# A change to a kernel

A Trainium2 kernel in raw Bass. Each change is traced through the code before it is run; then its result is given, and at the end why.

## The inputs

From the reference program:

~~~python
D_MODEL = 1024
BATCH = 1
SEQ = 128
DEPTH = 2
DEC_BATCH = 1
DEC_SEQ = 512
PAST_LEN = 128
GRID_W = 64
HEAD_DIM = 64
GQA_HEADS = 8
GQA_KV_HEADS = 2
GQA_GROUP = GQA_HEADS // GQA_KV_HEADS
GLA_HEADS = 4
GLA_DK = 64
GLA_DV = 128
GLA_RANK = 16
GLA_TAU = 16.0
GLA_CHUNK = 64
DIFF_HEADS = 4
DIFF_DV = 2 * HEAD_DIM
N_BRANCH = 3
BRANCH_W = 512
FFN_HIDDEN = ((8 * D_MODEL + 3 * 256 - 1) // (3 * 256)) * 256
ROPE_THETA = 10000.0
Q_BLOCK = 128
EPS = 1e-6
SPLIT_SIZES = (
    GQA_HEADS * HEAD_DIM, GQA_KV_HEADS * HEAD_DIM, GQA_KV_HEADS * HEAD_DIM,
    GLA_HEADS * GLA_DK, GLA_HEADS * GLA_DK, GLA_HEADS * GLA_DV, 2 * GLA_RANK, GLA_HEADS * GLA_DV,
    DIFF_HEADS * 2 * HEAD_DIM, DIFF_HEADS * 2 * HEAD_DIM, DIFF_HEADS * DIFF_DV,
    N_BRANCH * D_MODEL,
)
N_IN = sum(SPLIT_SIZES)
kernel_name = 'hybrid_diffusion_gqa_gla_diffattn_step'
~~~

The reference program's inputs, by name, type and shape:

~~~text
x_prompt: float32 [1, 128, 1024]
x_sample: float32 [1, 512, 1024]
c: float32 [1, 1024]
cache_gqa_k: float32 [1, 2, 128, 2, 64]
cache_gqa_v: float32 [1, 2, 128, 2, 64]
state_gla: float32 [1, 2, 2, 4, 64, 128]
cache_diff_k: float32 [1, 2, 128, 4, 2, 64]
cache_diff_v: float32 [1, 2, 128, 4, 128]
c_ctx: float32 [1024]
w_mod: float32 [2, 1024, 6144]
b_mod: float32 [2, 6144]
norm1: float32 [2, 1024]
norm2: float32 [2, 1024]
w_in: float32 [2, 1024, 6944]
gqa_q_norm: float32 [2, 64]
gqa_k_norm: float32 [2, 64]
gla_alpha_up: float32 [2, 2, 16, 256]
gla_alpha_bias: float32 [2, 2, 256]
gla_out_norm: float32 [2, 128]
diff_q_norm: float32 [2, 64]
diff_k_norm: float32 [2, 64]
diff_lambda: float32 [2, 4, 64]
diff_sub_norm: float32 [2, 128]
w_branch: float32 [2, 3, 512, 1024]
w_out: float32 [2, 1024, 1024]
w_ffn_in: float32 [2, 1024, 5632]
w_ffn_out: float32 [2, 2816, 1024]
~~~

## The kernel

This version passes the check below. Parts that the changes do not touch are left out, as marked.

~~~python
import math
from contextlib import ExitStack, contextmanager
import numpy as np
import concourse.bass as bass
from concourse import mybir
F32 = mybir.dt.float32
F32R = mybir.dt.float32r
I32 = mybir.dt.int32
ACT = mybir.ActivationFunctionType
ALU = mybir.AluOpType
AX = mybir.AxisListType
ds = bass.ds
P = 128
D = 1024
KT = D // P
DEPTH = 2
SEQ, DEC, PAST = 128, 512, 128
TT = (SEQ + DEC) // P
# ... lines 19 to 24 stand in the diff
RANK = 16
TAU = 16.0
CH = 64
NCH = T // CH
# ... lines 29 to 32 left out
W256 = 256
# ... lines 34 to 36 left out
K_ID, K_ONE, K_LAM = 0, 128, 258
# ... lines 38 to 44 left out
        self.sem, self.base, self.local = sem, 0, 0
    def step(self, ins, by=1):
        ins.then_inc(self.sem, by)
        self.local += by
        return self.sem, self.base + self.local
# ... lines 50 to 65 left out
    step = buf.ap[-1][0]
# ... lines 67 to 73 left out
class Stages:
    def __init__(self, nc, ctx):
        self.nc, self.ctx, self.sems = nc, ctx, {}
        at = self.at
# ... lines 78 to 85 left out
        def place(name, shape):
            t = at(name, shape, small[0])
            small[0] += -(-4 * int(np.prod(shape[1:])) // 32) * 32
            return t
        self.cst = place("cst", [P, K_COLS])
# ... lines 91 to 93 left out
        self.mod = place("mod", [P, 48, 2])
        self.aff = place("aff", [P, 2, KT, 2])
        self.nw = place("nw", [P, DEPTH, 2, KT])
        self.nlam = place("nlam", [P, DEPTH, 4])
# ... lines 98 to 100 left out
        self.sml = place("sml", [P, 160])
# ... lines 102 to 106 left out
        self.mrow = at("mrow", [P, 4, 512], 77824 + 8192)
# ... lines 108 to 138 left out
        self.g_sq = place("g_sq", [P, 2, P])
        self.rq = at("rq", [P, 8, TT, P], x1)
        self.glr = at("glr", [P, TT, BW], x1 + 20480)
        self.kv = at("kv", [P, 11, TT + 1, P], x0)
        a = x0 + 33792
        self.r_sq = at("r_sq", [P, 2 * T], a)
        self.r_t = at("r_t", [P, 2 * T], a + 5120)
        self.r_c = at("r_c", [P, 4, TT, HD], a + 10240)
# ... lines 147 to 157 stand in the diff
        self.gate = at("gate", [P, 2, T], x1 + 20480)
        self.gy = at("gy", [P, 2, T], x1 + 25600)
        n = x1 + 10240
        self.n_x = at("n_x", [P, 4, T], n)
        self.n_sq = at("n_sq", [P, 3, T], n + 10240)
        self.n_st = place("n_st", [P, 16])
        self.gH = at("gH", [P, 12, T], x0, F32R)
        self.gL = at("gL", [P, 12, T], x0 + 30720, F32R)
# ... lines 166 to 168 left out
        self.ps = ctx.enter_context(nc.psum_tensor("ps", [P, 8, 512], F32))
    def at(self, name, shape, offset, dt=F32):
        return self.nc.alloc_sbuf_tensor_at(name, shape, dt, offset=16512 + offset)
    def sem(self, name):
        if name not in self.sems:
            self.sems[name] = self.ctx.enter_context(self.nc.semaphore(name))
        return self.sems[name]
# ... lines 176 to 184 left out
def halves(ap):
    return ap.rearrange("p (h c) -> p h c", h=2)
def high_part(nc, m, act, slot, loaded, used=None):
# ... lines 188 to 207 left out
def next_low(engine, m, eng, nxt, to=None):
# ... lines 209 to 211 left out
def took_loads(sp, m, by=16):
    for slot in range(2):
# ... lines 214 to 216 left out
def load_out(sp, m, w, L, s, k0, nk, cols, slot, sem):
    src = w[ds(L, 1), k0 * P:(k0 + nk) * P, ds(s * cols, cols)].rearrange("a (k p) c -> p (a k) c", p=P)
# ... lines 219 to 231 left out
def transposed_tile(nc, m, slot, col, cols, nk, aH, aL, k0, pair, ks=None):
# ... lines 233 to 253 left out
def mod_slab(nc, pe, m, s, loaded, bank, at=None):
    pe.wait_ge(m.sem(f"mod_loaded{s % 4}"), 16 * loaded)
    return mod_groups(nc, m, m.modw[s % 4], bank, (s % 2) * W256 if at is None else at)
# ... lines 257 to 264 left out
def turn_mod(nc, m, n, bank, at=0):
    for t in range(n):
        last = nc.tensor.matmul(m.ps[:, bank, at + 2 * t:at + 2 * t + 2], m.mrow[:, t // 4, (t % 4) * P:(t % 4 + 1) * P],
                                m.sel[:, :], start=True, stop=True)
    return last
def add_mod_bias(nc, m, L, bank, t, n, at=0):
# ... lines 271 to 273 left out
def affine(nc, m, dve, order, L, n):
    first = (8, 32)[n]
    done = order.step(nc.vector.tensor_scalar(m.aff[:, n, :, :], m.mod[:, first:first + KT, :], 1.0, None, ALU.add))
# ... lines 277 to 281 left out
        last = nc.tensor.matmul(m.ps[:, bank + col // 512, col % 512:col % 512 + P],
                                m.n_st[:, 5 + n:6 + n].broadcast_to([P, P]), m.cst[:, K_ID:K_ID + P],
                                start=True, stop=True)
# ... lines 285 to 287 left out
        ins = engine.tensor_scalar(seg, seg, m.aff[:, which, k, c:c + 1], m.mod[:, (0, 24)[which] + k, c:c + 1],
                                   ALU.mult, ALU.add)
    return ins
def gla(nc, m, d, L, nxt):
    units = [(hp, dr) for hp in range(2) for dr in range(2)]
    def ds_at(idx, rows=slice(0, P)):
        tt, half = idx // 2, idx % 2
# ... lines 295 to 301 left out
                        sp.wait_ge(m.sem("slab_used"), 4 * u - 3 + j)
                    load_mod(sp, m, d, L, 8 + 4 * u + j)
                if u:
                    sp.wait_ge(m.sem("o_done"), 5 * u)
# ... lines 306 to 348 left out
                act.wait_ge(m.sem("slab_used"), 4 * u + 4)
# ... lines 350 to 379 left out
                    mod_slab(nc, pe, m, j, u + 1, 4 + j // 2).then_inc(m.sem("slab_used"), 1)
# ... lines 381 to 385 left out
                def scores(tt):
                    a = 5 * u + tt
                    if a >= 1:
                        pe.wait_ge(m.sem("a_masked"), a)
                    for hh in range(2):
                        h = slice(64 * hh, 64 * hh + 64)
                        last = nc.tensor.matmul(m.ps[:, 6 + hh, 0:P], tok(m.g_ki[h, :], tt),
                                                tok(m.g_qd[h, :], tt), start=True, stop=True)
                    last.then_inc(m.sem("a_done"), 1)
# ... lines 395 to 398 left out
                    pe.wait_ge(m.sem("mod_copied"), u)
# ... lines 400 to 422 left out
                    last.then_inc(m.sem("o_done"), 1)
                mod_slab(nc, pe, m, 3, u + 1, 5).then_inc(m.sem("slab_used"), 1)
# ... lines 425 to 436 left out
            def inverse(hp):
                return order.step(nc.vector.reciprocal(m.g_st[:, 40 + 10 * hp:50 + 10 * hp],
                                                       m.g_st[:, 20 + 10 * hp:30 + 10 * hp]))
# ... lines 440 to 477 left out
                    dve.wait_ge(m.sem("o_done"), 5 * u)
# ... lines 479 to 508 left out
                        dve.wait_ge(m.sem("o_done"), a - 1)
# ... lines 510 to 515 left out
                add_mod_bias(nc, m, L, 2, 16 + 8 * u, 8).then_inc(m.sem("mod_copied"), 1)
# ... lines 517 to 530 left out
                    dve.wait_ge(m.sem("o_done"), a + 1)
# ... lines 532 to 538 left out
            dve.wait_ge(m.sem("mod_copied"), 4)
# ... lines 540 to 546 left out
def project_attention(nc, m, d, L):
# ... lines 548 to 550 left out
    def place(s):
        if s < 4:
            return m.rq[:, 2 * s:2 * s + 2, :, :]
        b = {4: 8, 5: 0, 6: 2, 7: 4, 8: 6}[s]
        return m.kv[:, b:b + 2, 0:TT, :]
# ... lines 556 to 564 left out
    with m.block() as block:
# ... lines 566 to 595 left out
        def _(act):
# ... lines 597 to 608 left out
            def high(s):
# ... lines 610 to 612 left out
            for s in range(n):
# ... lines 614 to 622 left out
                            act.wait_ge(m.sem("turned"), turn + 1)
# ... lines 624 to 630 left out
                if s in normed:
# ... lines 632 to 637 left out
                                         ).then_inc(m.sem("squares"), 1)
# ... lines 639 to 641 left out
                    nc.scalar.activation(m.r_st[:, 1, 0:10 * nb], m.r_st[:, 0, 0:10 * nb], ACT.Sqrt, scale=1.0 / HD,
                                         bias=m.cst[:, K_LAM + 4:K_LAM + 5]).then_inc(m.sem("head_std"), 1)
                    q += 1
        @block.vector
        def _(dve):
# ... lines 647 to 649 left out
            for s, (_, kind) in enumerate(slabs):
# ... lines 651 to 656 left out
                dve.wait_ge(m.sem("squares"), q + 1)
# ... lines 658 to 664 left out
                marks = []
# ... lines 666 to 682 left out
                for b in range(nb):
                    xb = x[:, b, :, :].rearrange("p t (g u f) -> p (t g) u f", u=2, f=16)
                    tb = m.r_t[:, b * T:(b + 1) * T].rearrange("p (g u f) -> p g u f", u=2, f=16)[:, :, ::-1, :]
                    ins = nc.vector.tensor_tensor(xb, xb, tb, ALU.add)
                    if s == 4 or b == 0:
                        done = order.step(ins)
                if s == 4:
                    dve.wait_ge(*done)
                    for h in range(2):
                        ins = nc.vector.tensor_copy(m.kv[:, 10, 0:TT, (1 - h) * HD:(2 - h) * HD],
# ... lines 693 to 697 left out
        def _(pe):
            turn = 0
            for s in range(n):
                pe.wait_ge(m.sem("low_ready"), s + 1)
                for tt in range(TT):
# ... lines 703 to 706 left out
                    for after, buf, b, tiles, _ in turns[s]:
                        if after == tt:
                            pe.wait_ge(m.sem("normed"), s - 1)
                            if tiles > TT:
                                pe.wait_ge(m.sem("caches"), 6 * 16)
# ... lines 712 to 745 stand in the diff
            if more:
                for j in range(8):
                    if j >= 4:
                        sp.wait_ge(m.sem("slab_used"), j - 3)
                    load_mod(sp, m, d, L + 1, j)
            for j in range(2):
                next_load(sp, m, nxt, j, *(("slab_used", 8) if more else ()))
# ... lines 753 to 970 stand in the diff
                dve.wait_ge(*done)
                order.step(affine(nc, m, dve, order, L + 1, 0))
def merge(nc, m, d, L, nxt):
    rows = [m.rq[:, b, :, :] for b in range(4)] + \
           [m.glr[:, :, b * P:(b + 1) * P] for b in range(4)] + [m.rq[:, 4 + b, :, :] for b in range(4)]
    pairs = KT // 2
    with m.block() as block:
        @block.sync
        def _(sp):
            took_loads(sp, m)
            def loads(dp, first=0):
                for i in range(first, 3):
                    for kind in range(2):
                        sp.wait_ge(m.sem("low_ready"), dp * 6 + 2 * i + kind + 1)
                        load_merge(sp, m, d, L, dp, i, kind, m.sem(f"slab_loaded{kind}"))
# ... lines 986 to 992 left out
        def _(act):
            act.sem_inc(m.sem("gates_ready"), 2)
            act.sem_inc(m.sem("high_ready"), 1)
            nc.scalar.activation(m.sml[:, 20:40], m.sml[:, 0:20], ACT.Sqrt, scale=1.0 / P,
                                 bias=m.cst[:, K_LAM + 4:K_LAM + 5]).then_inc(m.sem("o_std"), 1)
            def high(dp, s):
                slot = s % 2
                act.wait_ge(m.sem(f"slab_loaded{slot}"), dp * 48 + 16 * (s // 2 + 1))
                act.wait_ge(m.sem("tile_done"), dp * 12 + 2 * s + 2)
# ... lines 1002 to 1008 stand in the diff
                if t == 8:
                    high(0, 1)
            def split(ks):
                for k in ks:
                    act.wait_ge(m.sem("mixed"), 4 * (k // 2 + 1))
                    nc.scalar.activation(m.hH[:, k, :], m.mix[:, k, :], ACT.Copy).then_inc(m.sem("mix_high"), 1)
            def round_(dp, first, last):
# ... lines 1016 to 1034 left out
        def _(dve):
            order = Signal(m.sem("dve_order"))
            dve.sem_inc(m.sem("low_ready"), 3)
            dve.sem_inc(m.sem("gated"), 2)
# ... lines 1039 to 1041 left out
            def low(dp, s):
                slot = s % 2
                n = SLAB if slot == 0 else 1024
                dve.wait_ge(m.sem("high_ready"), dp * 6 + s + 1)
                nc.vector.tensor_tensor(m.wL[:, slot, 0:n], m.raw[:, slot, 0:n], m.wH[:, slot, 0:n].bitcast(F32),
                                        ALU.subtract).then_inc(m.sem("low_ready"), 1)
# ... lines 1048 to 1055 stand in the diff
                    nc.vector.tensor_tensor(o, o, inv, ALU.mult).then_inc(m.sem("o_normed"), 1)
                if t == 8:
                    low(0, 1)
            def split(ks):
# ... lines 1060 to 1063 left out
            def round_(dp, first, last):
                for i in range(3):
# ... lines 1066 to 1072 left out
                    for c in range(2):
# ... lines 1074 to 1077 left out
                        nc.vector.tensor_tensor(halves(y), halves(m.gate[:, c, :]), m.ps[:, 4 + 2 * c:6 + 2 * c, 0:HALF],
                                                ALU.mult).then_inc(m.sem("gated"), 1)
                        dve.wait_ge(m.sem("gated"), dp * 6 + 2 * i + c + 1 + 2)
                        if i:
                            nc.vector.tensor_tensor(mix, mix, y, ALU.add).then_inc(m.sem("mixed"), 1)
                            dve.wait_ge(m.sem("mixed"), dp * 4 + 2 * i + c - 1)
            round_(0, True, False)
            for dp in range(1, pairs - 1):
                round_(dp, False, False)
            round_(pairs - 1, False, True)
            split((6, 7))
        @block.tensor
# ... lines 1090 to 1097 stand in the diff
                b = 2 * (2 + t % 2)
                for tt in range(CTX):
                    c = (tt % 2) * P + CH * (tt // 2)
                    nc.tensor.transpose(m.ps[:, b + tt // 2, c:c + P], rows[t][:, tt, :], m.cst[:, K_ID:K_ID + P])
                for h in range(2):
                    r = slice(CH * h, CH * h + CH)
                    c = 256 * (1 - h)
# ... lines 1105 to 1111 stand in the diff
            pe.wait_ge(m.sem("turned_low"), 12)
            def round_(dp, first):
                for i in range(3):
                    if not (first and i == 0):
                        pe.wait_ge(m.sem("low_ready"), dp * 6 + 2 * i + 3)
                        for c in range(2):
                            pe.wait_ge(m.sem("gates_ready"), dp * 6 + 2 * i + c + 1)
                            transposed_tile(nc, m, 0, c * P, W256, KT, m.hH, m.hL, 0, c).then_inc(m.sem("tile_done"), 1)
                    pe.wait_ge(m.sem("low_ready"), dp * 6 + 2 * i + 4)
                    for c in range(2):
                        pe.wait_ge(m.sem("gated"), dp * 6 + 2 * i + c + 1)
                        transposed_tile(nc, m, 1, c * P, W256, 4, m.oH, m.oL, 4 * i, 2 + c).then_inc(m.sem("tile_done"), 1)
# ... lines 1124 to 1126 left out
def add_gated(nc, m, k, gate_col, pair, signal):
    x = m.xT[:, ds(k, 1), :].rearrange("p a t -> p (a t)")
    src = psum_segments(m.ps, pair)
    for c, seg in enumerate(segments(x)):
        g = m.mod[:, ds(k + gate_col, 1), c:c + 1].rearrange("p a b -> p (a b)")
        ins = nc.vector.scalar_tensor_tensor(out=seg, in0=src[c], scalar=g, in1=seg, op0=ALU.mult, op1=ALU.add)
# ... lines 1133 to 1153 left out
def tile_count(slab):
    kind, _, _, s = slab
    return {OUT: 2, IN: 2, BACK: 1, COLS: 1 if s == 4 else 2, ROWS: TT}[kind]
def slab_size(slab):
    kind, _, nk, _ = slab
    return nk * (P if kind == BACK else W256)
def load_slab(sp, m, d, L, n, slab, sem):
    kind, f0, nk, s = slab
    to = m.slot_raw[n % 3][:, 0:slab_size(slab)].rearrange("p (k c) -> p k c", k=nk)
# ... lines 1163 to 1213 left out
def copy_gla_tile(nc, m, act, slab, c, t, done):
    kind, _, _, s = slab
    act.wait_ge(m.sem("tile_done"), done)
    if kind == ROWS:
        dst = m.lv if s < 2 else m.lg
# ... lines 1219 to 1223 left out
def head(nc, m, d):
    slabs = gla_slabs()
    N = len(slabs)
    at_load = loads_of(slabs)
    order8 = [0, 4, 1, 5, 2, 6, 3, 7]
    first = [sum(tile_count(x) for x in slabs[:n]) for n in range(N)]
# ... lines 1230 to 1238 left out
                    sp.wait_ge(m.sem("slab_used"), q - 4)
# ... lines 1240 to 1298 left out
                act.wait_ge(m.sem("slab_used"), 2 * p + 2)
# ... lines 1300 to 1394 left out
                    mod_groups(nc, m, m.head_w[q % 5], 6, part * W256).then_inc(m.sem("slab_used"), 1)
# ... lines 1396 to 1420 left out
def tail(nc, m, d, L):
    more = L + 1 < DEPTH
    slabs = tail_slabs(more)
    N = len(slabs)
# ... lines 1425 to 1650 left out
                last.then_inc(m.sem("turned"), 1)
# ... lines 1652 to 1654 left out
                dve.wait_ge(m.sem("turned"), tt + 1)
# ... lines 1656 to 1672 left out
        for L in range(DEPTH):
# ... lines 1674 to 1701 left out
    for half, pos in enumerate((t // 64, t % 64)):
# ... lines 1703 to 1725 left out
~~~

## The check

Each version is built for the chip and then run in the instruction-level simulator with its race detector on. The run must end, and the outputs must be finite and agree with the reference within bounds. A version can fail by a data race, a semaphore race, a deadlock, NaN or inf, wrong values, a read of memory that it has not written, or a refusal by the build. The simulator fills memory that was never written with NaN and refuses most reads of bytes that still belong to an earlier tile.

## Change 1, to the kernel above

~~~diff
--- before.py
+++ after.py
@@ -19,6 +19,7 @@
 CTX = TT - 1
 HALF = 320
 TILE_AT = [0, 128, 384, 512, 256]
+POS = [0, 1, 3, 4, 2]
 T = 2 * HALF
 HD = 64
 BW = 512
@@ -147,11 +148,11 @@
         self.r_s = at("r_s", [P, 4, TT, HD], a + 15360)
         self.r_tab = at("r_tab", [P, 2, TT, HD], a + 20480)
         self.r_st = at("r_st", [P, 4, 20], a + 23040)
-        self.e = at("e", [P, 4, T], a)
-        self.eT = at("eT", [P, 2, TT, P], a + 10240)
-        self.a_st = at("a_st", [P, 32, 8], a + 15360)
-        self.o_sq = at("o_sq", [P, 2, 2, P], a + 16384)
-        self.a_q = at("a_q", [P, 4, 16], a + 18432)
+        self.e = at("e", [P, 3, 2 * T], a)
+        self.eT = at("eT", [P, 2, 10, P], a + 15360)
+        self.a_st = at("a_st", [P, 40, 8], a + 25600)
+        self.o_sq = at("o_sq", [P, P], a + 26880)
+        self.a_q = at("a_q", [P, 4, 16], a + 27392)
         self.oH = at("oH", [P, 12, T], x0, F32R)
         self.oL = at("oL", [P, 12, T], x0 + 30720, F32R)
         self.mix = at("mix", [P, KT, T], x1)
@@ -712,34 +713,64 @@
                             if turn:
                                 pe.wait_ge(m.sem("turned_copied"), turn)
                             for t in range(tiles):
-                                last = nc.tensor.transpose(m.ps[:, 6 + t // 4, (t % 4) * P:(t % 4 + 1) * P],
+                                to = POS[t] if turn < 4 else t
+                                last = nc.tensor.transpose(m.ps[:, 6 + to // 4, (to % 4) * P:(to % 4 + 1) * P],
                                                            buf[:, b, t, :], m.cst[:, K_ID:K_ID + P])
                             last.then_inc(m.sem("turned"), 1)
                             turn += 1
+KEYS = [[0, 1, 2, 3, TT], [TT, 0, 1, 2, 3]]
 def attention(nc, m, d, L, nxt):
-    def gqa(qt, h):
-        return (qt, h // 2, h % 2, 8 if h // 4 == h % 2 else 10, 9, h // 4 * HD, (h % 2) * HD, None)
-    def quad(j):
-        return (CTX, 2 * j, None, None, None, None, None, "gqa" if j < 2 else "diff")
-    items = []
+    more = L + 1 < DEPTH
+    steps = []
     for qt in range(CTX):
-        items += [(qt, 4 + h, mp, h, 4 + h, 0, 0, mp) for h in range(4) for mp in range(2)]
-        items += [quad(qt)] + [gqa(qt, h) for h in range(8)]
-    units = [i for i, it in enumerate(items) if it[7] != 0]
-    unit_of = {i: u for u, i in enumerate(units)}
-    def blocks(i):
-        return {"gqa": 4, "diff": 2}.get(items[i][7], TT)
-    def mixes(upto):
-        return sum(items[j][7] in (1, "diff") for j in units[:upto + 1])
-    keys = [0, 1, 2, 3, TT]
-    def pair(i, n):
-        return m.ps[:, 2 * (i % 3):2 * (i % 3) + 2, :].rearrange("p b c -> p (b c)")[:, 0:n * P]
-    def quad_scores(i):
-        return m.ps[:, 2 * (i % 3):2 * (i % 3) + 2, 0:2 * P].rearrange("p b (j c) -> p b j c", c=P)
-    def quad_st(i):
-        return m.a_q[:, items[i][1] // 2, :]
-    more = L + 1 < DEPTH
-    mod_at = {2 + 5 * j: j for j in range(8)} if more else {}
+        for j in range(4):
+            steps += [("gqa", qt, j), ("diff", qt, j)]
+        steps.append(("ctx gqa" if qt < 2 else "ctx diff", CTX, 2 * (qt % 2)))
+    S = len(steps)
+    kind_of = [kind for kind, _, _ in steps]
+    e_blocks = {"gqa": 10, "diff": 5, "ctx gqa": 4, "ctx diff": 2}
+    o_blocks = {"gqa": 1, "diff": 1, "ctx gqa": 2, "ctx diff": 2}
+    parts_of = {"gqa": 2, "diff": 1, "ctx gqa": 1, "ctx diff": 1}
+    mod_at = {2 + 3 * j: j for j in range(8)} if more else {}
+    chunks, of_step = [], []
+    def add_chunk(first, n, o, mod, by):
+        c = len(chunks)
+        chunks.append((first, n, o, mod, by, sum(x[4] == by for x in chunks) + 1))
+        of_step[-1].append(c)
+    for s, kind in enumerate(kind_of):
+        of_step.append([])
+        n, o = e_blocks[kind], s - 1 if s else None
+        first = 0
+        while n - first > 4 or (n - first == 4 and o is not None):
+            add_chunk(first, 4, None, None, "act")
+            first += 4
+        add_chunk(first, n - first, o, None, "act" if kind == "diff" and s and kind_of[s - 1] == "gqa" else "dve")
+        if s in mod_at:
+            add_chunk(0, 0, None, mod_at[s], "act")
+    of_step.append([])
+    add_chunk(0, 0, S - 1, None, "dve")
+    e_count = [sum(parts_of[k] for k in kind_of[:s]) for s in range(S)]
+    o_chunk = {o: c for c, (_, _, o, _, _, _) in enumerate(chunks) if o is not None}
+    mixes = [sum(k in ("diff", "ctx diff") for k in kind_of[:s]) for s in range(S)]
+    def freed(c):
+        return m.sem({"act": "chunk_copied_act", "dve": "chunk_copied_dve"}[chunks[c][4]]), chunks[c][5]
+    def done_of(c):
+        return sum(x[3] is None for x in chunks[:c + 1])
+    def turned(s):
+        return done_of(max(c for c in of_step[s] if chunks[c][1]))
+    def bank(c):
+        return m.ps[:, 6 + c % 2, :]
+    def score_set(s):
+        return m.ps[:, 3 * (s % 2):3 * (s % 2) + 3, :].rearrange("p b c -> p (b c)")
+    def both(s):
+        flat_set = score_set(s)
+        return bass.AP(flat_set.tensor, flat_set.offset, [list(flat_set.ap[0]), [896, 2], [1, T]])
+    def quad(s):
+        flat_set = score_set(s)
+        return bass.AP(flat_set.tensor, flat_set.offset, [list(flat_set.ap[0]), [1024, 2], [P, 2], [1, P]])
+    def quad_st(s):
+        kind, _, j = steps[s]
+        return m.a_q[:, (0 if kind == "ctx gqa" else 2) + j // 2, :]
     with m.block() as block:
         @block.sync
         def _(sp):
@@ -753,218 +784,232 @@
             next_loaded(sp, m, nxt)
         @block.tensor
         def _(pe):
-            def scores(i):
-                qt, qb, half, kb, *_ = items[i]
-                j = i - 3
-                if j in unit_of:
-                    pe.wait_ge(m.sem("p_copied"), unit_of[j] + 1)
-                elif j >= 0:
-                    pe.wait_ge(m.sem("exp_done"), j + 1)
-                b = 2 * (i % 3)
+            def scores(s):
+                kind, qt, j = steps[s]
+                b = 3 * (s % 2)
+                if s >= 2:
+                    pe.wait_ge(m.sem("exp_done"), 2 * (s - 2) + 2)
+                low, high = slice(0, 64), slice(64, 128)
                 if qt < CTX:
-                    h = slice(64 * half, 64 * half + 64)
-                    q = m.rq[h, qb, qt, :]
-                    nc.tensor.matmul(m.ps[:, b, :], q, m.kv[h, kb, 0:4, :].rearrange("p t c -> p (t c)"),
-                                     start=True, stop=True)
-                    last = nc.tensor.matmul(m.ps[:, b + 1, 0:P], q, m.kv[h, kb, TT, :], start=True, stop=True)
+                    if kind == "gqa":
+                        qb, pos, kb = j, POS[qt], ((8, 10), (10, 8))[j // 2]
+                    else:
+                        qb, pos, kb = 4 + j, qt, (j, j)
+                    nc.tensor.matmul(m.ps[:, b + 1, 0:P], m.rq[low, qb, pos, :], m.kv[low, kb[0], TT, :],
+                                     start=True, stop=True).then_inc(m.sem("tail_scored"), 1)
+                    nc.tensor.matmul(m.ps[:, b + 2, :], m.rq[high, qb, pos, :],
+                                     m.kv[high, kb[1], 0:4, :].rearrange("p t c -> p (t c)"), start=True, stop=True)
+                    nc.tensor.matmul(m.ps[:, b, :], m.rq[low, qb, pos, :],
+                                     m.kv[low, kb[0], 0:4, :].rearrange("p t c -> p (t c)"), start=True, stop=True)
+                    pe.wait_ge(m.sem("tail_scored"), sum(x[1] < CTX for x in steps[:s + 1]))
+                    last = nc.tensor.matmul(m.ps[:, b + 1, 384:512], m.rq[high, qb, pos, :], m.kv[high, kb[1], TT, :],
+                                            start=True, stop=True)
                 else:
-                    for half in range(2):
-                        for j in range(2):
-                            h = slice(64 * half, 64 * half + 64)
-                            kb = gqa(qt, 2 * (qb + j) + half)[3] if qb < 4 else qb - 4 + j
-                            last = nc.tensor.matmul(m.ps[:, b + half, j * P:(j + 1) * P], m.rq[h, qb + j, qt, :],
+                    for i in range(2):
+                        for half, h in enumerate((low, high)):
+                            if kind == "ctx gqa":
+                                qb, pos, kb = j + i, POS[CTX], ((8, 10), (10, 8))[j // 2][half]
+                            else:
+                                qb, pos, kb = 4 + j + i, CTX, j + i
+                            last = nc.tensor.matmul(m.ps[:, b + 2 * half, i * P:(i + 1) * P], m.rq[h, qb, pos, :],
                                                     m.kv[h, kb, CTX, :], start=True, stop=True)
                 last.then_inc(m.sem("scores"), 1)
-            def weigh(u):
-                i = units[u]
-                mp = items[i][7]
-                slot = (i - 1) % 4 if mp == 1 else i % 4
-                pe.wait_ge(m.sem("exp_done"), i + 1)
-                if mp in (1, "diff"):
-                    pe.wait_ge(m.sem("mixed"), mixes(u))
-                for n in range(blocks(i)):
-                    last = nc.tensor.transpose(m.ps[:, 2 * (i % 3) + n // 4, (n % 4) * P:(n % 4 + 1) * P],
-                                               m.e[:, slot, n * P:(n + 1) * P], m.cst[:, K_ID:K_ID + P])
-                last.then_inc(m.sem("p_turned"), 1)
-            def values(u):
-                qt, qb, _, _, vb, vc, _, mp = items[units[u]]
-                pe.wait_ge(m.sem("p_copied"), u + 1)
-                if u >= 2:
-                    pe.wait_ge(m.sem("o_copied"), u - 1)
-                if u in mod_at:
-                    pe.wait_ge(m.sem("mod_copied"), mod_at[u] + 1)
-                if qt < CTX:
-                    w = HD if mp is None else P
-                    for n, kt in enumerate(keys):
-                        last = nc.tensor.matmul(m.ps[:, 6 + u % 2, 0:w], m.eT[:, u % 2, n, :], m.kv[:, vb, kt, vc:vc + w],
-                                                start=(n == 0), stop=(n == len(keys) - 1))
+            def values(s, out):
+                kind, qt, j = steps[s]
+                for c in of_step[s]:
+                    if chunks[c][1]:
+                        pe.wait_ge(*freed(c))
+                eT = m.eT[:, s % 2, :, :]
+                if kind == "gqa":
+                    v = slice(j // 2 * HD, (j // 2 + 1) * HD)
+                    for n in range(5):
+                        for half in range(2):
+                            last = nc.tensor.matmul(out[half * HD:(half + 1) * HD, 0:P], m.kv[:, 9, KEYS[half][n], v],
+                                                    eT[:, 5 * half + n, :], start=(n == 0), stop=(n == 4))
+                elif kind == "diff":
+                    for n in range(5):
+                        last = nc.tensor.matmul(out[:, 0:P], eT[:, n, :], m.kv[:, 4 + j, KEYS[0][n], :],
+                                                start=(n == 0), stop=(n == 4))
+                elif kind == "ctx gqa":
+                    v = slice(j // 2 * HD, (j // 2 + 1) * HD)
+                    for i in range(2):
+                        for half in range(2):
+                            last = nc.tensor.matmul(out[half * HD:(half + 1) * HD, i * P:(i + 1) * P], m.kv[:, 9, CTX, v],
+                                                    eT[:, 2 * half + i, :], start=True, stop=True)
                 else:
-                    for n in range(blocks(units[u])):
-                        v = m.kv[:, 9, CTX, qb // 2 * HD:(qb // 2 + 1) * HD] if mp == "gqa" else m.kv[:, qb + n, CTX, :]
-                        w = HD if mp == "gqa" else P
-                        last = nc.tensor.matmul(m.ps[:, 6 + u % 2, n * w:(n + 1) * w], m.eT[:, u % 2, n, :], v,
+                    for i in range(2):
+                        last = nc.tensor.matmul(out[:, i * P:(i + 1) * P], eT[:, i, :], m.kv[:, 4 + j + i, CTX, :],
                                                 start=True, stop=True)
-                last.then_inc(m.sem("o_done"), 1)
+                return last
             scores(0)
             scores(1)
-            for i in range(len(items)):
-                if i + 2 < len(items):
-                    scores(i + 2)
-                if i in unit_of:
-                    weigh(unit_of[i])
-                    if unit_of[i] >= 1:
-                        values(unit_of[i] - 1)
-                    u = unit_of[i]
-                    if u in mod_at:
-                        j = mod_at[u]
-                        pe.wait_ge(m.sem("o_copied"), u - 1)
-                        mod_slab(nc, pe, m, j, j // 4 + 1, 6 + u % 2, 0).then_inc(m.sem("slab_used"), 1)
-            values(len(units) - 1)
+            for s in range(S + 1):
+                if s + 2 < S:
+                    scores(s + 2)
+                for c in of_step[s]:
+                    first, n, o, mod, _, _ = chunks[c]
+                    if c >= 2:
+                        pe.wait_ge(*freed(c - 2))
+                    if n:
+                        parts = parts_of[kind_of[s]]
+                        pe.wait_ge(m.sem("e_ready"), e_count[s] + min(parts, (first + n + 4) // 5))
+                        for i in range(n):
+                            b = first + i
+                            last = nc.tensor.transpose(bank(c)[:, i * P:(i + 1) * P], m.e[:, s % 3, b * P:(b + 1) * P],
+                                                       m.cst[:, K_ID:K_ID + P])
+                    if o is not None:
+                        last = values(o, bank(c)[:, n * P:])
+                    if mod is not None:
+                        last = mod_slab(nc, pe, m, mod, mod // 4 + 1, 6 + c % 2, 0)
+                        last.then_inc(m.sem("slab_used"), 1)
+                    else:
+                        last.then_inc(m.sem("chunk_done"), 1)
             if more:
-                pe.wait_ge(m.sem("p_copied"), len(units))
+                pe.wait_ge(m.sem("mod_copied"), 8)
                 turn_mod(nc, m, 16, 0).then_inc(m.sem("mod_turned"), 1)
         @block.gpsimd
         def _(pool):
             done = 0
-            for u, i in enumerate(units):
-                qt, qb, *_, mp = items[i]
-                if mp in (1, "diff"):
+            for kind, qt, j in steps:
+                if kind in ("diff", "ctx diff"):
                     done += 1
                     pool.wait_ge(m.sem("o_squared"), done)
-                    for j in range(1 if mp == 1 else 2):
-                        o = m.rq[:, qb + j, qt, :]
+                    for i in range(1 if kind == "diff" else 2):
+                        o = m.rq[:, 4 + j + i, qt, :]
                         nc.gpsimd.tensor_tensor(o, o, m.subn[:, L, :], ALU.mult).then_inc(m.sem("pool_order"), 1)
         @block.scalar
         def _(act):
-            def exp(i):
-                act.wait_ge(m.sem("maximum"), i + 1)
-                old = [u for u, j in enumerate(units) if j <= i - 4 or (items[j][7] == 1 and j - 1 <= i - 4)]
-                if old:
-                    act.wait_ge(m.sem("p_turned"), old[-1] + 1)
-                if items[i][0] < CTX:
-                    ins = nc.scalar.activation(m.e[:, i % 4, :], pair(i, TT), ACT.Exp, bias=m.a_st[:, i % 32, 0:1],
-                                               accum_out=m.a_st[:, i % 32, 1:2])
+            def exp(s):
+                act.wait_ge(m.sem("maximum"), s + 1)
+                if s >= 3:
+                    act.wait_ge(m.sem("chunk_done"), turned(s - 3))
+                if steps[s][1] < CTX:
+                    for half in range(2):
+                        nc.scalar.activation(m.e[:, s % 3, half * T:(half + 1) * T], both(s)[:, half, :], ACT.Exp,
+                                             bias=m.a_st[:, s, half:half + 1], accum_out=m.a_st[:, s, 2 + half:3 + half]
+                                             ).then_inc(m.sem("exp_done"), 1)
                 else:
                     for n in range(4):
-                        ins = nc.scalar.activation(m.e[:, i % 4, n * P:(n + 1) * P], quad_scores(i)[:, n // 2, n % 2, :],
-                                                   ACT.Exp, bias=quad_st(i)[:, n:n + 1], accum_out=quad_st(i)[:, 4 + n:5 + n])
-                ins.then_inc(m.sem("exp_done"), 1)
-            def copy(u):
-                i = units[u]
-                n = blocks(i)
-                act.wait_ge(m.sem("p_turned"), u + 1)
-                if u >= 2:
-                    act.wait_ge(m.sem("o_done"), u - 1)
-                nc.scalar.activation(m.eT[:, u % 2, 0:n, :].rearrange("p t c -> p (t c)"), pair(i, n), ACT.Copy
-                                     ).then_inc(m.sem("p_copied"), 1)
-            def square(u):
-                qt, qb, *_, mp = items[units[u]]
-                if mp in (1, "diff"):
-                    act.wait_ge(m.sem("o_copied"), u + 1)
-                    if mixes(u) > 2:
-                        act.wait_ge(m.sem("o_squared"), mixes(u) - 2)
-                    for j in range(1 if mp == 1 else 2):
-                        g = (qb + j - 4) * TT + qt
-                        ins = nc.scalar.activation(m.o_sq[:, mixes(u) % 2, j, :], m.rq[:, qb + j, qt, :], ACT.Square,
-                                                   accum_out=m.sml[:, g:g + 1])
-                    ins.then_inc(m.sem("o_squared"), 1)
+                        ins = nc.scalar.activation(m.e[:, s % 3, n * P:(n + 1) * P], quad(s)[:, n // 2, n % 2, :], ACT.Exp,
+                                                   bias=quad_st(s)[:, n:n + 1], accum_out=quad_st(s)[:, 4 + n:5 + n])
+                    ins.then_inc(m.sem("exp_done"), 2)
+            def square(s):
+                kind, qt, j = steps[s]
+                act.wait_ge(*freed(o_chunk[s]))
+                for i in range(1 if kind == "diff" else 2):
+                    g = (j + i) * TT + qt
+                    ins = nc.scalar.activation(m.o_sq[:, :], m.rq[:, 4 + j + i, qt, :], ACT.Square,
+                                               accum_out=m.sml[:, g:g + 1])
+                ins.then_inc(m.sem("o_squared"), 1)
             exp(0)
-            for i in range(len(items)):
-                if i + 1 < len(items):
-                    exp(i + 1)
-                if i in unit_of:
-                    copy(unit_of[i])
-                    if unit_of[i] >= 2:
-                        square(unit_of[i] - 2)
-                    if unit_of[i] in mod_at:
-                        u, j = unit_of[i], mod_at[unit_of[i]]
-                        act.wait_ge(m.sem("slab_used"), j + 1)
-                        nc.scalar.activation(m.mrow[:, j // 2, (j % 2) * W256:(j % 2 + 1) * W256],
-                                             m.ps[:, 6 + u % 2, 0:W256], ACT.Copy).then_inc(m.sem("mod_copied"), 1)
-                if i == (60 if more else 4):
+            for s in range(S + 1):
+                if s + 1 < S:
+                    exp(s + 1)
+                for c in of_step[s]:
+                    first, n, o, mod, by, _ = chunks[c]
+                    if mod is not None:
+                        act.wait_ge(m.sem("slab_used"), mod + 1)
+                        nc.scalar.activation(m.mrow[:, mod // 2, (mod % 2) * W256:(mod % 2 + 1) * W256],
+                                             bank(c)[:, 0:W256], ACT.Copy).then_inc(m.sem("mod_copied"), 1)
+                        act.sem_inc(m.sem("chunk_copied_act"), 1)
+                    elif by == "act":
+                        act.wait_ge(m.sem("chunk_done"), done_of(c))
+                        ins = nc.scalar.activation(m.eT[:, s % 2, first:first + n, :].rearrange("p t c -> p (t c)"),
+                                                   bank(c)[:, 0:n * P], ACT.Copy)
+                        if o is not None:
+                            _, qt, j = steps[o]
+                            ins = nc.scalar.activation(m.rq[:, j, POS[qt], :], bank(c)[:, n * P:(n + 1) * P], ACT.Copy)
+                        ins.then_inc(m.sem("chunk_copied_act"), 1)
+                if s >= 2 and kind_of[s - 2] in ("diff", "ctx diff"):
+                    square(s - 2)
+                if s == (28 if more else 3):
                     next_high(nc, m, act, nxt)
-            square(len(units) - 2)
-            square(len(units) - 1)
+            if kind_of[S - 1] in ("diff", "ctx diff"):
+                square(S - 1)
         @block.vector
         def _(dve):
             order = Signal(m.sem("dve_order"))
-            def maximum(i):
-                dve.wait_ge(m.sem("scores"), i + 1)
-                if items[i][0] < CTX:
-                    ins = nc.vector.tensor_reduce(m.a_st[:, i % 32, 0:1], pair(i, TT), AX.X, ALU.max, negate=True)
+            def maximum(s):
+                dve.wait_ge(m.sem("scores"), s + 1)
+                if steps[s][1] < CTX:
+                    ins = nc.vector.tensor_reduce(m.a_st[:, s, 0:2], both(s), AX.X, ALU.max, negate=True)
                 else:
-                    ins = nc.vector.tensor_reduce(quad_st(i)[:, 0:4].rearrange("p (b j) -> p b j", b=2), quad_scores(i),
+                    ins = nc.vector.tensor_reduce(quad_st(s)[:, 0:4].rearrange("p (b j) -> p b j", b=2), quad(s),
                                                   AX.X, ALU.max, negate=True)
                 ins.then_inc(m.sem("maximum"), 1)
-            def inverse(u):
-                i = units[u]
-                dve.wait_ge(m.sem("exp_done"), i + 1)
-                if items[i][0] == CTX:
-                    a = quad_st(i)
-                    done = order.step(nc.vector.reciprocal(a[:, 8:12], a[:, 4:8]))
-                    if items[i][7] == "diff":
+            def weigh(s):
+                kind = kind_of[s]
+                a = m.a_st[:, s, :]
+                e = m.e[:, s % 3, :]
+                if kind == "gqa":
+                    for half in range(2):
+                        dve.wait_ge(m.sem("exp_done"), 2 * s + half + 1)
+                        done = order.step(nc.vector.reciprocal(a[:, 4 + half:5 + half], a[:, 2 + half:3 + half]))
                         dve.wait_ge(*done)
-                        done = order.step(nc.vector.scalar_tensor_tensor(out=a[:, 12:14], in0=a[:, 4:6],
-                                                                         scalar=m.nlam[:, L, 0:1], in1=a[:, 10:12],
-                                                                         op0=ALU.mult, op1=ALU.mult))
-                        dve.wait_ge(*done)
-                        for j in range(2):
-                            first, second = [m.e[:, i % 4, n * P:(n + 1) * P] for n in (j, 2 + j)]
-                            ins = nc.vector.scalar_tensor_tensor(out=first, in0=second, scalar=a[:, 12 + j:13 + j],
-                                                                 in1=first, op0=ALU.mult, op1=ALU.add)
-                        ins.then_inc(m.sem("mixed"), 1)
+                        eh = e[:, half * T:(half + 1) * T]
+                        nc.vector.tensor_scalar(eh, eh, a[:, 4 + half:5 + half], None, ALU.mult
+                                                ).then_inc(m.sem("e_ready"), 1)
                     return done
-                n = TT * P
-                a = m.a_st[:, i % 32, :]
-                done = order.step(nc.vector.reciprocal(a[:, 2:3], a[:, 1:2]))
-                if items[i][7] == 1:
-                    b = m.a_st[:, (i - 1) % 32, :]
+                dve.wait_ge(m.sem("exp_done"), 2 * s + 2)
+                if kind == "diff":
+                    done = order.step(nc.vector.reciprocal(a[:, 4:6], a[:, 2:4]))
                     dve.wait_ge(*done)
-                    done = order.step(nc.vector.scalar_tensor_tensor(out=a[:, 3:4], in0=b[:, 1:2], scalar=m.nlam[:, L, 0:1],
-                                                                     in1=a[:, 2:3], op0=ALU.mult, op1=ALU.mult))
+                    done = order.step(nc.vector.scalar_tensor_tensor(out=a[:, 6:7], in0=a[:, 2:3], scalar=m.nlam[:, L, 0:1],
+                                                                     in1=a[:, 5:6], op0=ALU.mult, op1=ALU.mult))
                     dve.wait_ge(*done)
-                    nc.vector.scalar_tensor_tensor(out=m.e[:, (i - 1) % 4, 0:n], in0=m.e[:, i % 4, 0:n],
-                                                   scalar=a[:, 3:4], in1=m.e[:, (i - 1) % 4, 0:n],
-                                                   op0=ALU.mult, op1=ALU.add).then_inc(m.sem("mixed"), 1)
-                    done = order.step(nc.vector.reciprocal(a[:, 2:3], b[:, 1:2]))
+                    tail_, main = slice(T, T + P), slice(T + P, 2 * T)
+                    nc.vector.scalar_tensor_tensor(out=e[:, 0:512], in0=e[:, main], scalar=a[:, 6:7], in1=e[:, 0:512],
+                                                   op0=ALU.mult, op1=ALU.add)
+                    nc.vector.scalar_tensor_tensor(out=e[:, 512:T], in0=e[:, tail_], scalar=a[:, 6:7], in1=e[:, 512:T],
+                                                   op0=ALU.mult, op1=ALU.add).then_inc(m.sem("e_ready"), 1)
+                    return done
+                a = quad_st(s)
+                done = order.step(nc.vector.reciprocal(a[:, 8:12], a[:, 4:8]))
+                dve.wait_ge(*done)
+                if kind == "ctx gqa":
+                    eq = e[:, 0:512].rearrange("p (n c) -> p n c", n=4)
+                    nc.vector.tensor_tensor(eq, eq, a[:, 8:12].unsqueeze(2).broadcast_to([P, 4, P]), ALU.mult
+                                            ).then_inc(m.sem("e_ready"), 1)
+                    return done
+                done = order.step(nc.vector.scalar_tensor_tensor(out=a[:, 12:14], in0=a[:, 4:6], scalar=m.nlam[:, L, 0:1],
+                                                                 in1=a[:, 10:12], op0=ALU.mult, op1=ALU.mult))
+                dve.wait_ge(*done)
+                for j in range(2):
+                    first, second = e[:, j * P:(j + 1) * P], e[:, (2 + j) * P:(3 + j) * P]
+                    ins = nc.vector.scalar_tensor_tensor(out=first, in0=second, scalar=a[:, 12 + j:13 + j], in1=first,
+                                                         op0=ALU.mult, op1=ALU.add)
+                ins.then_inc(m.sem("e_ready"), 1)
                 return done
-            def out(u, done):
-                i = units[u]
-                qt, qb, half, _, _, _, oc, mp = items[i]
-                dve.wait_ge(*done)
-                dve.wait_ge(m.sem("o_done"), u + 1)
-                if qt == CTX:
-                    a = quad_st(i)
-                    if mp == "gqa":
-                        dst = m.rq[:, qb:qb + 2, qt, :].rearrange("p j (h c) -> p h j c", h=2)
-                        src = m.ps[:, 6 + u % 2, 0:4 * HD].rearrange("p (h j c) -> p h j c", h=2, j=2)
-                        inv = a[:, 8:12].rearrange("p (h j) -> p h j", h=2).unsqueeze(3).broadcast_to([P, 2, 2, HD])
-                    else:
-                        dst = m.rq[:, qb:qb + 2, qt, :]
-                        src = m.ps[:, 6 + u % 2, 0:2 * P].rearrange("p (j c) -> p j c", j=2)
-                        inv = a[:, 8:10].unsqueeze(2).broadcast_to([P, 2, P])
-                    nc.vector.tensor_tensor(dst, src, inv, ALU.mult).then_inc(m.sem("o_copied"), 1)
-                    return
-                if mp is None and half == 0:
-                    dve.wait_ge(m.sem("scores"), i + 2)
-                w = HD if mp is None else P
-                nc.vector.tensor_scalar(m.rq[:, qb, qt, oc:oc + w], m.ps[:, 6 + u % 2, 0:w], m.a_st[:, i % 32, 2:3],
-                                        None, ALU.mult).then_inc(m.sem("o_copied"), 1)
+            def out(s, src):
+                kind, qt, j = steps[s]
+                if kind == "gqa":
+                    return nc.vector.tensor_copy(m.rq[:, j, POS[qt], :], src[:, 0:P])
+                if kind == "diff":
+                    return nc.vector.tensor_scalar(m.rq[:, 4 + j, qt, :], src[:, 0:P], m.a_st[:, s, 4:5], None, ALU.mult)
+                src = src[:, 0:2 * P].rearrange("p (j c) -> p j c", j=2)
+                if kind == "ctx gqa":
+                    return nc.vector.tensor_copy(m.rq[:, j:j + 2, POS[CTX], :], src)
+                inv = quad_st(s)[:, 8:10].unsqueeze(2).broadcast_to([P, 2, P])
+                return nc.vector.tensor_tensor(m.rq[:, 4 + j:6 + j, CTX, :], src, inv, ALU.mult)
             maximum(0)
             maximum(1)
-            marks = []
-            for i in range(len(items)):
-                if i in unit_of and items[i][7] != 1:
-                    marks.append(inverse(unit_of[i]))
-                elif items[i][7] == 0:
-                    marks.append(inverse(unit_of[i + 1]))
-                if i + 2 < len(items):
-                    maximum(i + 2)
-                if i in unit_of and unit_of[i] >= 1:
-                    out(unit_of[i] - 1, marks[unit_of[i] - 1])
-                if i == (62 if more else 6):
+            for s in range(S + 1):
+                if s < S:
+                    weigh(s)
+                if s + 2 < S:
+                    maximum(s + 2)
+                for c in of_step[s]:
+                    first, n, o, mod, by, _ = chunks[c]
+                    if by == "dve":
+                        dve.wait_ge(m.sem("chunk_done"), done_of(c))
+                        if n:
+                            ins = nc.vector.tensor_copy(m.eT[:, s % 2, first:first + n, :].rearrange("p t c -> p (t c)"),
+                                                        bank(c)[:, 0:n * P])
+                        if o is not None:
+                            ins = out(o, bank(c)[:, n * P:])
+                        ins.then_inc(m.sem("chunk_copied_dve"), 1)
+                if s == (30 if more else 5):
                     next_low(nc.vector, m, dve, nxt)
-            out(len(units) - 1, marks[-1])
             if more:
                 dve.wait_ge(m.sem("mod_turned"), 1)
                 done = order.step(add_mod_bias(nc, m, L + 1, 0, 0, 16))
@@ -1002,7 +1047,11 @@
                 n = SLAB if slot == 0 else 1024
                 nc.scalar.activation(m.wH[:, slot, 0:n], m.raw[:, slot, 0:n], ACT.Copy).then_inc(m.sem("high_ready"), 1)
             for t in range(12):
-                act.wait_ge(m.sem("turned"), t + 1)
+                if t < 4:
+                    nc.scalar.activation(m.oH[:, t, :], m.rq[:, t, :, :].rearrange("p t c -> p (t c)"), ACT.Copy
+                                         ).then_inc(m.sem("turned_high"), 1)
+                    continue
+                act.wait_ge(m.sem("turned"), t - 3)
                 pair = 2 + t % 2
                 nc.scalar.activation(halves(m.oH[:, t, :]), m.ps[:, 2 * pair:2 * pair + 2, 0:HALF], ACT.Copy
                                      ).then_inc(m.sem("turned_high"), 1)
@@ -1048,8 +1097,14 @@
             for t in range(12):
                 dve.wait_ge(m.sem("turned_high"), t + 1)
                 pair = 2 + t % 2
-                nc.vector.tensor_tensor(halves(m.oL[:, t, :]), m.ps[:, 2 * pair:2 * pair + 2, 0:HALF],
-                                        halves(m.oH[:, t, :]).bitcast(F32), ALU.subtract).then_inc(m.sem("turned_low"), 1)
+                high = m.oH[:, t, :].bitcast(F32)
+                if t < 4:
+                    ins = nc.vector.tensor_tensor(m.oL[:, t, :], m.rq[:, t, :, :].rearrange("p t c -> p (t c)"), high,
+                                                  ALU.subtract)
+                else:
+                    ins = nc.vector.tensor_tensor(halves(m.oL[:, t, :]), m.ps[:, 2 * pair:2 * pair + 2, 0:HALF],
+                                                  halves(high), ALU.subtract)
+                ins.then_inc(m.sem("turned_low"), 1)
                 if 1 <= t < 5:
                     o = m.rq[:, 3 + t, :, :]
                     inv = m.sml[:, 40 + TT * (t - 1):40 + TT * t].unsqueeze(2).broadcast_to([P, TT, P])
@@ -1090,8 +1145,8 @@
         def _(pe):
             pe.sem_inc(m.sem("tile_done"), 4)
             steps = [(c, k) for c in range(2) for k in range(KT)]
-            for t in range(12):
-                if t >= 2:
+            for t in range(4, 12):
+                if t >= 6:
                     pe.wait_ge(m.sem("turned_low"), t - 1)
                 if t >= 8:
                     pe.wait_ge(m.sem("o_normed"), t - 7)
@@ -1105,7 +1160,7 @@
                     last = nc.tensor.transpose(m.ps[:, b + h, c:c + CH], rows[t][r, CTX, :],
                                                m.cst[r, K_ID + CH * h:K_ID + CH * h + CH])
                 last.then_inc(m.sem("turned"), 1)
-                for c, k in steps[4 * t // 3:4 * (t + 1) // 3]:
+                for c, k in steps[2 * t - 8:2 * t - 6]:
                     last = transposed_tile(nc, m, 0, c * P, W256, KT, m.hH, m.hL, 0, c, [k])
                     if k == KT - 1:
                         last.then_inc(m.sem("tile_done"), 1)
~~~

### Trace

1. Hunks in order.
 - `POS` is added.
 - `e`, `eT`, `a_st`, `o_sq` are resized, and `a_q` is moved.
 - `project_attention` places tiles of turns 0 to 3 by `POS`.
 - `attention` is rewritten. Scores use bank sets 0-2 and 3-5, chunks use banks 6/7, and the semaphores include `tail_scored`, `exp_done`, `e_ready`, `chunk_done`, `chunk_copied_act`, `chunk_copied_dve`, `o_squared`, `mod_copied`.
 - `merge` copies `rq` blocks 0-3 straight into `oH`/`oL`; its PE loop runs t = 4..11.

2. Space. `e` is 3·1280·4 = 15360 bytes, `eT` 10240 (to 25600), `a_st` 1280 (to 26880), `o_sq` 512 (to 27392), `a_q` 256 (to 27648). From x0+33792 that ends at x0+61440, exactly where `oL` (x0+30720+30720) ends. It therefore needs no bytes beyond what `oL` already holds. `kv` is 11·6·128·4 = 33792, so it touches `e` without overlap.

3. Score layout. `both(s)` takes columns 0..639 and 896..1535 of three banks. Half 1 starts with bank b+1 columns 384:512 (the tail key), matching `KEYS[1] = [TT,0,1,2,3]`. The key pair `((8, 10), (10, 8))[j // 2]` equals the old choice for h = 2j+half. The diff mix adds `main` onto 0:512 and `tail_` onto 512:640, which pairs the same keys. The scale l1·nlam/l2, followed by 1/l1 in `out`, is the old formula.

4. Do two row tiles write bank b+1 at once? The Trainium skill's PSUM page says TensorE writes from different row tiles may not share a bank in time. The low tail increments `tail_scored`, and the high tail is behind `pe.wait_ge(m.sem("tail_scored"), ...)`. Context scores put low in b and high in b+2. Closed.

5. Accumulation. In gqa `values`, the two halves write partitions 0:64 and 64:128, which are disjoint quadrants, so the interleaved `start` flags do not clear each other. Transposes sharing the bank never accumulate.

6. Chunks by hand, S = 36.
 - s=0: (0,4),(4,4) act, (8,2) dve.
 - s=1 diff: (0,4) act, (4,1,o=0) act.
 - s=2 gqa: two act, (8,2,o=1) dve, then mod 0.
 - A ctx gqa step gives (0,4) act and (4,0,o) dve; `turned` skips n = 0.
 - gqa after ctx diff needs 2+2 blocks = 512 columns, one bank.
 - The `e_ready` thresholds for gqa are 1, 2, 2, covering the blocks read.

7. Deadlock. PE `scores(s+2)` needs `exp_done` 2s+2, and `exp(s)` was issued one iteration earlier. `exp(s+1)` needs `maximum` s+2, issued by DVE before its s-1 chunks. DVE finishes the chunks of s-1 before `weigh(s)`, while PE waits for `c-2` and, in `values`, for the chunks of the step before. No cycle appears. The last pass has one chunk (o=35), freed by dve, then the `mod_copied` 8 wait.

8. Reuse of `e` and `eT`. `exp(s)` waits for `turned(s-3)`. The copy into `eT[s%2]` waits for a chunk of step s, issued by PE after `values(s-2)`. Both close. `turn_mod` writes bank 0; set 0's last reader is step 34, and PE has waited on that step's `e_ready`, which follows its `exp_done`.

9. The mod chunk's release. The old code gave bank 6 + u%2 back through `mod_copied`, attached to the activation: `pe.wait_ge(m.sem("mod_copied"), mod_at[u] + 1)`. The new code keeps `.then_inc(m.sem("mod_copied"), 1)` on the activation but frees the bank with a separate `act.sem_inc(m.sem("chunk_copied_act"), 1)`. PE's only release wait is `pe.wait_ge(*freed(c - 2))`, which names `chunk_copied_act`. Is that increment a completion signal? The PSUM page answers that sem ops run on the sequencer, which waits only for earlier instructions to be dispatched, so an increment on such an instruction can fire while the engine instruction is in flight.

10. First trip, s=2. Chunks are numbered 0-2 (s=0), 3-4 (s=1), 5-7 (s=2), mod = 8 in bank 6. `chunk_copied_act` counts: chunks 0, 1, 3, 4, 5, 6 give 1..6, and mod gives 7. Chunk 9 (s=3, act) uses bank 7. Chunk 10 uses bank 6 and waits for `chunk_copied_act` >= 7, met by the bare `sem_inc`. PE then transposes into bank 6 while the activation may still be reading `bank(c)[:, 0:W256]`.

11. Does another wait cover it? Chunk 10's transposes need `e_ready` of step 3, from `exp(3)`, which ACT issues before the mod copy in iteration 2. `values(2)` waits on chunks 5, 6, 7 only. `mod_copied` is waited for just once, at 8, near the end. Nothing orders the read before the write.

12. At s=5 (diff) the same increment also touches counting. Chunk c-1 is an act copy whose own increment is pending; `slab_used` can already be met, since `mod_slab` waits only for c-2. The bare `sem_inc` could then supply the count meant for that copy: a semaphore race, but later than step 10.

13. `o_sq`. It was `[P, 2, 2, P]` with the wait `m.sem("o_squared"), mixes(u) - 2`; it is now `[P, P]` with no such wait. For a ctx diff step, `square` issues two activations back to back into the same bytes. ACT is strict FIFO by the skill; these are discarded values, so this is a weaker write-after-write suspicion. It first arises at step 26.

14. `rq` and squares. A diff result is always written by a dve chunk, and `square` waits for `freed(o_chunk[s])`. Pool waits on `o_squared` before its in-place multiply. Ordered.

15. `merge`. `rq` blocks 0-3 are [feature, token] in `POS` order, which is `TILE_AT`/128, so 640 contiguous columns match. ACT waits `turned` t-3, PE waits `turned_low` t-1 for pair reuse at t >= 6, and slices 2t-8:2t-6 cover 0..15. `o_normed` is issued at DVE t = 1..4, and t=4 needs only PE's first turn. No stall. Which turns carry the four q blocks is in omitted lines.

16. Values, space and the wait graph hold up. The weak point is the bank release by a bare sequencer increment: first PE writing bank 6 in step 3 against the ACT copy of mod 0, then the count mix at s=5, then `o_sq`. The forecast is a data race; it escapes only if that increment is treated as following the activation's completion.

Verdict before the run: it fails with a data race (chance of passing: 40 in 100).

### Result

The version failed with a data race.

~~~text
PsumBankConflict: PSUM bank conflict (core 0): PE WRITE(ps) and the earlier Activation READ(ps) both use PSUM bank 6, partitions 0-31, and nothing orders them: the earlier instruction is Activation instruction #241 and engine PE is only synchronized with Activation instructions through #240.
Prior Instruction I-5235 : ACT Activation wait:S[slab_used]>=1 out=[dt.float32@mrow_75_set:[[2048, 128], [1, 256]]] in=[dt.float32@ps_set+3072:[[4096, 128], [1, 256]], 0, 1, 0] func=ActivationFunctionType.Copy  update:S[mod_copied]++1
Current Instruction I-4213 :  PE Matmult wait:S[e_ready]>=6 out=[dt.float32@ps_set+3072:[[4096, 128], [1, 128]]] in=[dt.float32@cst_55_set:[[264, 128], [1, 128]], dt.float32@e_122_set+512:[[3840, 128], [1, 128]]] start_tensor_calc=True stop_tensor_calc=True is_transpose=True tile_size=(128, 128) tile_position=(0, 0) 
~~~

## Trying a fix

Steps 9 to 11 found it. Activation #241, the copy of mod 0 with `slab_used` >= 1 and `mod_copied`++, reads bank 6. PE's transpose of `e` from column 512, with `e_ready` >= 6, is chunk 10, released by the bare `act.sem_inc`. The copy itself must increment `chunk_copied_act`.

~~~diff
--- before.py
+++ after.py
@@ -866,5 +866,5 @@
                         last.then_inc(m.sem("chunk_done"), 1)
             if more:
-                pe.wait_ge(m.sem("mod_copied"), 8)
+                pe.wait_ge(*freed(max(c for c in range(len(chunks)) if chunks[c][3] is not None)))
                 turn_mod(nc, m, 16, 0).then_inc(m.sem("mod_turned"), 1)
         @block.gpsimd
@@ -911,6 +911,5 @@
                         act.wait_ge(m.sem("slab_used"), mod + 1)
                         nc.scalar.activation(m.mrow[:, mod // 2, (mod % 2) * W256:(mod % 2 + 1) * W256],
-                                             bank(c)[:, 0:W256], ACT.Copy).then_inc(m.sem("mod_copied"), 1)
-                        act.sem_inc(m.sem("chunk_copied_act"), 1)
+                                             bank(c)[:, 0:W256], ACT.Copy).then_inc(m.sem("chunk_copied_act"), 1)
                     elif by == "act":
                         act.wait_ge(m.sem("chunk_done"), done_of(c))
~~~

The count of `chunk_copied_act` is unchanged, but its seventh increment now comes from the completed read of bank 6, which also cures the mix in step 12. The wait before `turn_mod` names the last mod chunk, so all of `mrow` is written. No printed line of this stage still needs `mod_copied`. The main risk is the doubt of step 13: back-to-back squares into one `o_sq`, which this fault may have hidden. Chance of passing: 77 in 100.

The patched version failed with a data race.

~~~text
RaceCondition: Single-core race (core 0)
WRITE(o_sq_125) without proper synchronization with prior op WRITE(o_sq_125) which is Activation instruction #373, but this WRITE is only synchronized with Activation instructions through #372.
Prior Instruction I-5482 : ACT Activation wait:S[chunk_copied_dve]>=15 out=[dt.float32@o_sq_125_set:[[128, 128], [1, 128]], dt.float32@sml_66_set+17:[[160, 128], [1, 1]]] in=[dt.float32@rq_113_set+4736:[[5120, 128], [1, 128]], 0, 1, 0] func=ActivationFunctionType.Square  update:S[o_squared]++1
Current Instruction I-5493 : ACT Activation wait:S[chunk_copied_dve]>=16 out=[dt.float32@o_sq_125_set:[[128, 128], [1, 128]], dt.float32@sml_66_set+4:[[160, 128], [1, 1]]] in=[dt.float32@rq_113_set+3072:[[5120, 128], [1, 128]], 0, 1, 0] func=ActivationFunctionType.Square 
~~~

### A second try, on top of the first

The first fault is gone; the race it hid is the suspicion of step 13, though across two steps. Prior #373 writes `sml` column 17, which is `(j + i) * TT + qt` for j = 3, qt = 2: the diff step 25. The current write has column 4, so j = 0, qt = 4: the ctx diff step 26. Both dump squares into the same `o_sq`, and the current one waits only for `chunk_copied_dve` >= 16, which says nothing of #373. The change shrank `o_sq` and dropped the wait on `o_squared`. The two squares inside step 26, the two inside step 35, and steps 34 to 35 have the same slip. Each square must wait for the one before. More slots would need bytes beyond `a_q`, where step 2 leaves none, so `o_squared` counts every square and Pool's threshold follows.

~~~diff
--- before.py
+++ after.py
@@ -873,5 +873,5 @@
             for kind, qt, j in steps:
                 if kind in ("diff", "ctx diff"):
-                    done += 1
+                    done += o_blocks[kind]
                     pool.wait_ge(m.sem("o_squared"), done)
                     for i in range(1 if kind == "diff" else 2):
@@ -897,9 +897,11 @@
                 kind, qt, j = steps[s]
                 act.wait_ge(*freed(o_chunk[s]))
+                before = sum(o_blocks[k] for k in kind_of[:s] if k in ("diff", "ctx diff"))
                 for i in range(1 if kind == "diff" else 2):
                     g = (j + i) * TT + qt
-                    ins = nc.scalar.activation(m.o_sq[:, :], m.rq[:, 4 + j + i, qt, :], ACT.Square,
-                                               accum_out=m.sml[:, g:g + 1])
-                ins.then_inc(m.sem("o_squared"), 1)
+                    if before + i:
+                        act.wait_ge(m.sem("o_squared"), before + i)
+                    nc.scalar.activation(m.o_sq[:, :], m.rq[:, 4 + j + i, qt, :], ACT.Square,
+                                         accum_out=m.sml[:, g:g + 1]).then_inc(m.sem("o_squared"), 1)
             exp(0)
             for s in range(S + 1):
~~~

Squares are issued in step order, so `before + i` is exactly the number already issued and each wait is met by an earlier ACT instruction: no deadlock. The total is 16 diff squares plus 4 context squares, 20, and Pool's `done` ends at 20 by the same `o_blocks`. Pool still multiplies only after both squares of its step. No space moves. What remains is a fault later than step 26 or in `merge`, which the simulator has not yet reached. Chance of passing: 84 in 100.

The patched version passed the check.

The pass confirms both repairs together; the patched version was not run on a chip. It cures both faults and keeps the one `o_sq` slot. That this stage may drop `mod_copied` also rests on how counts pass from one block to the next, which is in left-out lines; the pass agrees with it. The second try's list of pairs leaves one out: the squares of steps 32 and 34. ACT issues no `exp` and no copy between them, and the waits behind chunk (0,2,o=34) name only ACT work issued before the square of step 32. The wait before every square covers this pair too. "Each square must wait for the one before" is too strong: steps 1 and 3, for instance, are already ordered through the chunk counts. "step 2 leaves none" is a guess: step 2 only gives where `oL` ends, and what lies beyond is in left-out lines.

## Why change 1 failed

The deciding rule is on the Trainium skill's PSUM page: sequencer instructions, semaphore ops included, wait only for dispatch of earlier engine instructions, so the increment belongs on the instruction that reads the bank. Before the change, PE's wait named `mod_copied`, which sat on the activation.

The second rule concerns the dump tile. Two writes of ACT to the same bytes, with nothing between them that shows the first one's completion, are a race to the checker, even though the values are never read. Issue order on ACT does not satisfy it. Before the change two slots by `mixes(u) % 2`, a further index `j` and the wait for `mixes(u) - 2` kept every such pair apart. After it, what protects most squares is the chain through PE and DVE between their steps. That chain is missing where squares follow one another closely.

A chip is exposed to the first fault: that page measures a TensorE write against a ScalarE read in one bank and quadrant as `PSUM_COLLISION` with wrong data. Whether this pair overlaps in time was not run. In the second fault the bytes at stake are discarded, and no run shows harm on a chip.

The trace in hindsight. The forecast was right. Steps 9 to 11 decided it, and the first result settles the doubt left in step 16: the checker does not treat the `sem_inc` as following the copy's completion.

The count mix of step 12 was never reported. In the patched version the mod increment is on the activation, so it comes in order behind the copy before it.

Step 13 ranked `o_sq` as the weaker suspicion, partly because ACT is strict FIFO, yet it was a fault that fails the check by itself once the first is gone. It looked at the two squares inside one ctx diff step; the reported pair crosses from the diff step before, one square earlier. Step 15 leaves open which turns carry the q blocks, since those lines are omitted; the pass agrees with its reading.

To carry over. When a change gives a PSUM bank's release a new semaphore, check that the increment sits on an engine instruction whose completion shows that the read is done, most simply the read itself; if it sits on a separate `sem_inc` after it, check that another wait or an explicit drain shows that the read is done. When it also shrinks a dump tile and drops its wait, look for neighbouring writes to the same bytes, on one engine too.
